# A change to a kernel

A Trainium2 kernel in Tile. Each change is traced through the code before it is run; then its result is given, and at the end why.

## The inputs

From the reference program:

~~~python
D_MODEL = 1024
BATCH = 1
SEQ = 1024
DEPTH = 1
RET_HEADS = 4
RET_HEAD_DIM = 128
RET_WIDTH = RET_HEADS * RET_HEAD_DIM
RET_CHUNK = 128
ROPE_BASE = 10000.0
SGU_GROUPS = 4
SGU_GROUP_DIM = 128
SGU_WIDTH = SGU_GROUPS * SGU_GROUP_DIM
SGU_CHUNK = 128
MIX_WIDTH = RET_WIDTH + SGU_WIDTH
PROJ_WIDTH = 4 * RET_WIDTH + 2 * SGU_WIDTH
D_FF = 2816
CONV_WIDTH = 3
EPS = 1e-6
kernel_name = "hymba_style_retention_sgu_convffn"
_first_inputs = setup_inputs
_narrow_inputs = setup_inputs
_drawn_inputs = setup_inputs
def setup_inputs(seed: int = 0) -> dict:
    key = jax.random.key(seed)
    ks = jax.random.split(key, 16)
    f32 = jnp.float32
    nrm = lambda k, shape, scale: jax.random.normal(k, shape, f32) * scale
    return {
        "x": nrm(ks[0], (BATCH, SEQ, D_MODEL), 1.0),
        "mix_norm_g": 1.0 + nrm(ks[1], (DEPTH, D_MODEL), 0.01),
        "w_in": nrm(ks[2], (DEPTH, D_MODEL, PROJ_WIDTH), D_MODEL ** -0.5),
        "ret_norm_g": 1.0 + nrm(ks[3], (DEPTH, RET_WIDTH), 0.01),
        "sgu_ln_g": 1.0 + nrm(ks[4], (DEPTH, SGU_GROUPS, SGU_GROUP_DIM), 0.01),
        "sgu_ln_b": nrm(ks[5], (DEPTH, SGU_GROUPS, SGU_GROUP_DIM), 0.01),
        "sgu_w_s": nrm(ks[6], (DEPTH, SGU_GROUPS, SGU_CHUNK, SGU_CHUNK), SGU_CHUNK ** -0.5),
        "sgu_b_s": 1.0 + nrm(ks[7], (DEPTH, SGU_GROUPS, SGU_CHUNK), 0.01),
        "w_out": nrm(ks[8], (DEPTH, MIX_WIDTH, D_MODEL), MIX_WIDTH ** -0.5),
        "ffn_norm_g": 1.0 + nrm(ks[9], (DEPTH, D_MODEL), 0.01),
        "w_up": nrm(ks[10], (DEPTH, D_MODEL, 2 * D_FF), D_MODEL ** -0.5),
        "conv_w": nrm(ks[11], (DEPTH, CONV_WIDTH, 2 * D_FF), CONV_WIDTH ** -0.5),
        "conv_b": nrm(ks[12], (DEPTH, 2 * D_FF), 0.01),
        "w_down": nrm(ks[13], (DEPTH, D_FF, D_MODEL), D_FF ** -0.5),
        "final_norm_g": 1.0 + nrm(ks[14], (D_MODEL,), 0.01),
    }
def setup_inputs(seed=0):
    import zlib
    import numpy as np
    out = dict(_first_inputs(seed))
    spreads = {}
    factors = {'mix_norm_g': 5.241,
     'ret_norm_g': 8.0,
     'sgu_ln_g': 8.0,
     'sgu_ln_b': 8.0,
     'sgu_b_s': 8.0,
     'ffn_norm_g': 8.0,
     'conv_b': 8.0,
     'final_norm_g': 5.738}
    for name, (base, spread) in spreads.items():
        noise = np.random.default_rng([zlib.crc32(name.encode()), seed]).standard_normal(out[name].shape)
        drawn = base * np.exp(spread * noise) if base else spread * noise
        out[name] = __import__('jax').numpy.asarray(drawn.astype(out[name].dtype))
    for name, factor in factors.items():
        out[name] = (out[name] * factor).astype(out[name].dtype)
    return out
def setup_inputs(seed=0):
    out = dict(_narrow_inputs(seed))
    wider = {'ret_norm_g': 8.2,
     'sgu_ln_g': 11.4,
     'sgu_ln_b': 10.43,
     'sgu_b_s': 8.06,
     'ffn_norm_g': 5.55,
     'conv_b': 5.52,
     'final_norm_g': 6.42}
    for name, times in wider.items():
        mean = out[name].mean()
        out[name] = (mean + times * (out[name] - mean)).astype(out[name].dtype)
    return out
def setup_inputs(seed=0):
    import zlib
    import numpy as np
    out = dict(_drawn_inputs(seed))
    spreads = {}
    factors = {}
    for name, (base, spread) in spreads.items():
        noise = np.random.default_rng([zlib.crc32(name.encode()), seed]).standard_normal(out[name].shape)
        drawn = base * np.exp(spread * noise) if base else spread * noise
        out[name] = __import__('jax').numpy.asarray(drawn.astype(out[name].dtype))
    for name, factor in factors.items():
        out[name] = (out[name] * factor).astype(out[name].dtype)
    return out
~~~

## The kernel

This version passes the check below.

~~~python
import math
from contextlib import ExitStack
import numpy as np
import concourse.bass as bass
import concourse.tile as tile
from concourse import mybir
from concourse._compat import with_exitstack
F32 = mybir.dt.float32
F32R = mybir.dt.float32r
AF = mybir.ActivationFunctionType
ALU = mybir.AluOpType
P = 128
D = 1024
S = 1024
KT = D // P
NCH = S // P
NH = 4
NG = 4
FF = 2816
FT = FF // P
HALF = 512
EPS = 1e-6
PAIR = (P, 2, HALF)
KH = FT // 2
NB = 4 * KH
def host_constants():
    f = np.float32
    half = P // 2
    inv = np.power(10000.0, -np.arange(half) / half).astype(f)
    ang = (np.arange(S, dtype=f)[:, None] * inv[None, :]).astype(f)
    cos, sin = np.cos(ang).astype(f), np.sin(ang).astype(f)
    cosT = np.concatenate([cos.T, cos.T], 0)
    sinT = np.concatenate([sin.T, -sin.T], 0)
    lg = np.log(f(1.0) - np.power(f(2.0), f(-5.0) - np.arange(NH, dtype=f))).astype(f)
    pos = np.arange(P, dtype=f)
    diff = pos[None, :] - pos[:, None]
    scale = f(P ** -0.5)
    dm = np.where(diff[None] >= 0, np.exp(lg[:, None, None] * np.maximum(diff, f(0))[None]), f(0)).astype(f)
    maskT = (dm * scale).transpose(1, 0, 2)
    kdec = (np.exp(lg[:, None] * (f(P) - f(1) - pos)[None]).astype(f) * scale).T
    qdec = np.exp(lg[:, None] * (pos + f(1))[None]).astype(f)
    cdec = np.exp(lg * f(P)).astype(f)
    tri = (pos[:, None] <= pos[None, :]).astype(f)
    return {
        "mq": np.ascontiguousarray(np.stack([maskT, np.broadcast_to(qdec[None], (P, NH, P))], 2).astype(f)),
        "rope": np.ascontiguousarray(np.stack([cosT, sinT], 1).astype(f)),
        "kdec": np.ascontiguousarray(kdec.astype(f)),
        "tri": tri,
        "ident": np.eye(P, dtype=f),
        "cdec": [float(c) for c in cdec],
    }
HC = host_constants()
VEC = {"g1": (0, 8), "g2": (8, 8), "gf": (16, 8), "gr": (24, 4), "lng": (28, 4), "kdec": (32, 4), "cw": (36, 132), "cb": (168, 44)}
NVEC = 212
@with_exitstack
def decoder_layer(ctx, tc, io, out):
    nc = tc.nc
    cp = ctx.enter_context(tc.tile_pool(name="cp", bufs=1))
    up = ctx.enter_context(tc.tile_pool(name="up", bufs=38))
    hp = ctx.enter_context(tc.tile_pool(name="hp", bufs=4))
    wp = ctx.enter_context(tc.tile_pool(name="wp", bufs=3))
    sp = ctx.enter_context(tc.tile_pool(name="sp", bufs=2))
    pp = ctx.enter_context(tc.tile_pool(name="pp", bufs=4, space=bass.MemoryType.PSUM))
    dp = ctx.enter_context(tc.tile_pool(name="dp", bufs=1, space=bass.MemoryType.DRAM))
    def U(name, dt=F32, shape=(P, 1024)):
        return up.tile(list(shape), dt, tag="u", name=name)
    def H(name, shape=(P, 512)):
        return hp.tile(list(shape), F32, tag="h", name=name)
    def A(name):
        return pp.tile([P, HALF], F32, tag="acc", name=name, bufs=5)
    def M(name, shape=(P, 512)):
        return pp.tile(list(shape), F32, tag="sm", name=name, bufs=3)
    def W(name):
        return wp.tile([P, 8, P], F32, tag="w", name=name, bufs=4)
    vec = cp.tile([P, NVEC], F32, name="vec")
    ident = cp.tile([P, P], F32, name="ident")
    ones = cp.tile([P, P], F32, name="ones")
    tri = cp.tile([P, P], F32, name="tri")
    epst = cp.tile([P, 1], F32, name="epst")
    mhalf = cp.tile([P, 8], F32, name="mhalf")
    rc1 = cp.tile([P, 8], F32, name="rc1")
    def V(key, j=None):
        o, n = VEC[key]
        return vec[:, o:o + n] if j is None else vec[:, o + j:o + j + 1]
    hs = lambda t, h: t[:, h * HALF:(h + 1) * HALF]
    cut = lambda n: slice(n * P, (n + 1) * P)
    def split_w(src, name, tile=None, eng=None):
        n = src.shape[1]
        if tile:
            wh, wl = tile(name + "h"), tile(name + "l")
        else:
            wh = wp.tile([P, 8, P], F32R, tag="wh", name=name + "h")
            wl = wp.tile([P, 8, P], F32R, tag="wl", name=name + "l")
        nc.scalar.activation(wh[:, :n], src, AF.Copy)
        (eng or nc.vector).tensor_tensor(wl[:, :n], src, wh[:, :n].bitcast(F32), ALU.subtract)
        return wh, wl
    def load_w(src, name, n=KT, tile=None):
        w = W(name)
        nc.sync.dma_start(w[:, :n], src)
        return split_w(w[:, :n], name, tile)
    def split(src, name):
        h, l = U(name + "h", F32R, src.shape), U(name + "l", F32R, src.shape)
        nc.scalar.activation(h, src, AF.Copy)
        nc.vector.tensor_tensor(l, src, h.bitcast(F32), ALU.subtract)
        return h, l
    def mm(ps, w, r):
        wh, wl = w
        n = len(r)
        for k in range(n):
            rh, rl = r[k]
            for t, (a, b) in enumerate(((wh, rh), (wh, rl), (wl, rh))):
                a = a[k] if isinstance(a, list) else a[:, k]
                nc.tensor.matmul(ps, a, b, start=(k == 0 and t == 0), stop=(k == n - 1 and t == 2))
    def product(ps, w, r, start):
        wh, wl = w
        n = len(r)
        todo = [(wh, k, b) for k in range(n) for b in r[k]] + [(wl, k, r[k][0]) for k in range(n)]
        for i, (a, k, b) in enumerate(todo):
            nc.tensor.matmul(ps, a[:, k], b, start=(start and i == 0), stop=(i == 3 * n - 1), skip_group_check=not start)
    def UW(name):
        return U(name, F32, (P, 8, P))
    class Unit:
        def __init__(u, ws, R, name, tile=W, kh=4):
            u.wa, u.wb = ws
            u.kh = kh
            u.a = [u.wa[:, o:o + kh] for o in (0, kh)] if not isinstance(u.wa, list) else u.wa
            u.R, u.name, u.tile = R, name, tile
        def sub(u, o, a, b, op=ALU.subtract, eng=None):
            (eng or nc.vector).tensor_tensor(o, a, b, op)
        def prep(u, src, key, eng=None):
            h, l = split_w(src, u.name + key, eng=eng)
            return [(h[:, o:o + u.kh], l[:, o:o + u.kh]) for o in range(0, src.shape[1], u.kh)]
        def prep_a(u, eng=None):
            u.La = u.prep(u.wa, "a", eng)
        def sums_s(u, eng=None):
            k = u.kh
            u.s = s = u.tile(u.name + "s")[:, :2 * k]
            u.sub(s[:, :k], u.wb[:, :k], u.wb[:, k:], ALU.add, eng)
            u.sub(s[:, k:], s[:, :k], u.a[0], eng=eng)
        def split_s(u):
            u.Ls = u.prep(u.s, "b")
        def prep_s(u):
            u.sums_s()
            u.split_s()
        def sums_t(u, eng=None):
            k = u.kh
            u.t = t = u.tile(u.name + "t")[:, :2 * k]
            u.sub(t[:, k:], u.a[1], u.s[:, k:], eng=eng)
            u.sub(t[:, :k], u.a[0], u.wb[:, :k], eng=eng)
        def split_t(u):
            u.Lt = u.prep(u.t, "c")
        def prep_t(u):
            u.sums_t()
            u.split_t()
        def prep_b(u):
            u.Lb = u.prep(u.wb[:, u.kh:], "d")[0]
        def m1(u, bank=A):
            u.X = bank(u.name + "X")
            product(u.X, u.La[0], u.R["R11"], True)
        def n1(u):
            u.s1 = H(u.name + "p1")
            nc.scalar.activation(u.s1, u.X, AF.Copy)
        def m2(u):
            u.Z = A(u.name + "Z")
            product(u.Z, u.La[1], u.R["R21"], True)
        def n2(u):
            u.ra = U(u.name + "ra")
            u.sub(hs(u.ra, 0), u.Z, u.s1, ALU.add)
        def m5(u):
            u.Y = A(u.name + "Y")
            product(u.Y, u.Ls[0], u.R["T1"], True)
        def n5(u):
            u.s5 = H(u.name + "p5")
            nc.scalar.activation(u.s5, u.Y, AF.Copy)
        def m6(u):
            product(u.X, u.Ls[1], u.R["T2"], False)
        def n6(u):
            u.s6 = H(u.name + "p6")
            nc.scalar.activation(u.s6, u.X, AF.Copy)
        def m3(u):
            product(u.Y, u.Lt[1], u.R["R22"], False)
        def n3(u):
            u.sub(hs(u.ra, 1), u.Y, u.s6, ALU.add)
        def m7(u):
            product(u.X, u.Lt[0], u.R["T3"], False)
        def n7(u):
            u.rb = U(u.name + "rb")
            u.sub(hs(u.rb, 1), u.X, u.s5, ALU.add)
        def m4(u):
            product(u.X, u.Lb, u.R["T4"], False)
        def n4(u):
            nc.scalar.activation(hs(u.rb, 0), u.X, AF.Copy)
        def p(u, i, *k):
            getattr(u, f"m{i}")(*k)
            getattr(u, f"n{i}")()
    def load_pair(srcs, name, tile=W):
        ws = [tile(f"{name}w{j}")[:, :src.shape[1]] for j, src in enumerate(srcs)]
        for w, src in zip(ws, srcs):
            nc.sync.dma_start(w, src)
        return ws
    def finish(u):
        u.prep_s()
        u.p(5)
        u.p(6)
        u.prep_t()
        u.p(3)
        u.p(7)
        u.prep_b()
        u.p(4)
        return u.ra, u.rb
    def unit(srcs, R, name):
        u = Unit(load_pair(srcs, name), R, name)
        u.prep_a()
        u.p(1)
        u.p(2)
        return finish(u)
    def block(R, key, parts):
        R[key] = []
        for j, p in enumerate(parts):
            h, l = split(p, f"{key}{j}")
            R[key] += [(h[:, m], l[:, m]) for m in range(p.shape[1])]
    def sub2(eng, o, a, b):
        for j in range(2):
            eng.tensor_tensor(o[j], a[j], b[j], ALU.subtract)
    def both(us, *names):
        for n in names:
            for u in us:
                u.p(n) if isinstance(n, int) else getattr(u, n)()
    wk = [H(f"wk0{j}", (P, 4, P)) for j in range(2)]
    wq, wsv = W("wq0"), W("wsv0")
    wv, wg = UW("wv0"), UW("wg0")
    raw = [[U(f"x{half}{j}", F32, PAIR) for j in range(4)] for half in range(2)]
    r11, r21, r12, r22 = raw[0][:2], raw[0][2:], raw[1][:2], raw[1][2:]
    nc.vector.memset(ones, 1.0)
    nc.vector.memset(epst, EPS)
    nc.vector.memset(mhalf, -0.5)
    with tc.manual_schedule(engines={mybir.EngineType.SP}):
        def ldx(half, j):
            nc.sync.dma_start(raw[half][j], io["xT"][:, 2 * j:2 * j + 2, half * HALF:(half + 1) * HALF])
        nc.sync.dma_start(vec, io["vec"])
        nc.sync.dma_start(wk[0], io["w_in"][:, 4, :4])
        ldx(0, 0)
        ldx(0, 1)
        nc.sync.dma_start(wk[1], io["w_in"][:, 4, 4:])
        nc.sync.dma_start(wv, io["w_in"][:, 8])
        ldx(0, 2)
        ldx(0, 3)
        nc.sync.dma_start(wsv, io["w_in"][:, 20])
        ldx(1, 0)
        ldx(1, 1)
        nc.sync.dma_start(wq, io["w_in"][:, 0])
        ldx(1, 2)
        ldx(1, 3)
        nc.sync.dma_start(wg, io["w_in"][:, 12])
    R = {k: [] for k in ("R11", "R21", "T1", "T2", "R22", "T3", "T4")}
    def hi_lo(key, t, j=None):
        h, l = [U(f"{key}{len(R[key])}{i}", F32R, PAIR) for i in "hl"]
        if j is None:
            nc.scalar.activation(h, t, AF.Copy)
            nc.vector.tensor_tensor(l, t, h.bitcast(F32), ALU.subtract)
        else:
            for m in range(2):
                nc.scalar.activation(h[:, m], t[:, m], AF.Identity, scale=V("g1", 2 * j + m))
            for m in range(2):
                nc.vector.scalar_tensor_tensor(l[:, m], t[:, m], V("g1", 2 * j + m), h[:, m].bitcast(F32), ALU.mult, ALU.subtract)
        R[key] += [(h[:, m], l[:, m]) for m in range(2)]
    def gain(t, j, pool):
        for m in range(2):
            if pool:
                nc.gpsimd.tensor_scalar(t[:, m], t[:, m], V("g1", 2 * j + m), None, ALU.mult)
            else:
                nc.scalar.activation(t[:, m], t[:, m], AF.Identity, scale=V("g1", 2 * j + m))
    a0, b0 = us = [Unit([wk, wq], R, "A0"), Unit([wv, wg], R, "B0", UW)]
    g0 = Unit([wsv, None], R, "G0")
    def split_a(u, j):
        h, l = split_w(u.a[j], f"{u.name}a{j}")
        u.La += [(h, l)]
    def sub(o, a, b):
        nc.vector.tensor_tensor(o, a, b, ALU.subtract)
    xn = []
    ss1 = sp.tile([P, 8], F32, tag="ss", name="ss1")
    def load_xn(a, b):
        for n in range(a, b):
            xn.append(U(f"xn{n}"))
            nc.sync.dma_start(xn[n], io["xN"][:, n])
    def squares(a, b):
        for n in range(a, b):
            nc.scalar.activation(xn[n], xn[n], AF.Square, accum_out=ss1[:, n:n + 1])
    with tc.manual_schedule(engines={mybir.EngineType.PE, mybir.EngineType.DVE, mybir.EngineType.Activation}):
        a0.La = []
        split_a(a0, 0)
        hi_lo("R11", r11[0], 0)
        hi_lo("R11", r11[1], 1)
        for j in range(2):
            gain(r11[j], j, True)
        a0.m1()
        split_a(a0, 1)
        b0.prep_a()
        b0.m1()
        hi_lo("R21", r21[0], 2)
        a0.n1()
        hi_lo("R21", r21[1], 3)
        a0.m2()
        g0.prep_a()
        b0.n1()
        b0.m2()
        gain(r12[0], 0, False)
        nc.vector.tensor_tensor(r11[0], r12[0], r11[0], ALU.subtract)
        a0.n2()
        gain(r12[1], 1, False)
        g0.m1(M)
        nc.vector.tensor_tensor(r11[1], r12[1], r11[1], ALU.subtract)
        hi_lo("T1", r11[0])
        b0.n2()
        a0.sums_s()
        hi_lo("T1", r11[1])
        g0.n1()
        g0.m2()
        a0.split_s()
        gain(r22[0], 2, False)
        a0.m5()
        gain(r22[1], 3, False)
        b0.sums_s()
        g0.n2()
        load_xn(0, 3)
        sub(r11[0], r22[0], r11[0])
        b0.split_s()
        sub(r11[1], r22[1], r11[1])
        a0.n5()
        b0.m5()
        for j in range(2):
            hi_lo("T2", r11[j])
        for j in range(2):
            nc.gpsimd.tensor_tensor(r12[j], r22[j], r12[j], ALU.subtract)
        b0.n5()
        a0.m6()
        hi_lo("R22", r22[0])
        a0.sums_t(nc.gpsimd)
        hi_lo("R22", r22[1])
        b0.m6()
        b0.sums_t(nc.gpsimd)
        a0.split_t()
        b0.split_t()
        for j in range(2):
            gain(r21[j], 2 + j, False)
        sub2(nc.gpsimd, r21, r21, r11)
        a0.n6()
        b0.n6()
        a0.m3()
        b0.m3()
        hi_lo("T3", r12[0])
        hi_lo("T3", r12[1])
        a0.n3()
        a0.m7()
        a0.prep_b()
        b0.n3()
        hi_lo("T4", r21[0])
        b0.m7()
        a0.n7()
        hi_lo("T4", r21[1])
        b0.prep_b()
        a0.m4()
        b0.n7()
        squares(0, 3)
        b0.m4()
        a0.n4()
        b0.n4()
    load_xn(3, NCH)
    rope = [U("cosR"), U("sinR")]
    nc.sync.dma_start(ident, io["ident"])
    for j in range(2):
        nc.sync.dma_start(rope[j], io["rope"][:, j])
    nc.sync.dma_start(tri, io["tri"])
    early = [(u.ra, u.rb) for u in us]
    def rstd_columns(ss, width, name):
        n = ss.shape[1]
        ms = sp.tile([P, 8], F32, tag="ms", name=name + "ms")
        nc.vector.tensor_scalar(ms[:, :n], ss, 1.0 / width, EPS, ALU.mult, ALU.add)
        rc = sp.tile([P, 8], F32, tag="rc", name=name + "rc")
        nc.gpsimd.tensor_tensor(rc[:, :n], ms[:, :n], mhalf[:, :n], ALU.pow)
        return rc
    squares(3, NCH)
    nc.vector.tensor_copy(rc1, rstd_columns(ss1, D, "r1"))
    rb1 = U("rb1")
    dg = U("dg", F32, (P, 8, P))
    nc.vector.tensor_tensor(dg, ident.unsqueeze(1).to_broadcast([P, 8, P]), rc1.unsqueeze(2).to_broadcast([P, 8, P]), ALU.mult)
    for half in range(2):
        ps = M(f"r1bc{half}")
        nc.tensor.matmul(ps, ones, dg[:, half * 4:(half + 1) * 4], start=True, stop=True)
        nc.scalar.activation(hs(rb1, half), ps, AF.Copy)
    for j in range(2):
        nc.vector.tensor_tensor(rope[j], rope[j], rb1, ALU.mult)
    mixd = dp.tile([P, 8, S], F32, name="mixd")
    chunks = lambda t: t.rearrange("p (n c) -> p n c", c=P)
    def rotate(t, b):
        nc.vector.tensor_tensor(b[0:64], t[64:128], rope[1][64:128], ALU.mult)
        nc.vector.tensor_tensor(b[64:128], t[0:64], rope[1][0:64], ALU.mult)
        nc.vector.tensor_tensor(t, t, rope[0], ALU.mult)
        nc.gpsimd.tensor_tensor(t, t, b, ALU.add)
    def small4(name, f, n=4):
        ps = M(name, (P, 4, P))
        for j in range(n):
            f(ps[:, j], j)
        return ps
    def mixed(half):
        cols = slice(half * HALF, (half + 1) * HALF)
        rows = [(0, 2), (4, 6), (2, 3), (6, 7)]
        ld = [U(f"mr{half}{a}", F32, (P, b - a, HALF)) for a, b in rows]
        for t, (a, b) in zip(ld, rows):
            nc.sync.dma_start(t, mixd[:, a:b, cols])
        res = []
        for t, (a, b) in zip(ld, rows):
            hi, lo = split(t, f"mx{half}{a}")
            res += [(hi[:, m], lo[:, m]) for m in range(b - a)]
        return res
    MIX = [0, 1, 4, 5, 2, 6, 3, 7]
    for h in range(NH):
        hc = sp.tile([P, 4, P], F32, tag="hc", name=f"hc{h}")
        nc.sync.dma_start(hc[:, 0:2], io["mq"][:, h])
        kT, qT = early[0] if h == 0 else unit([io["w_in"][:, 4 + h], io["w_in"][:, h]], R, f"A{h}")
        kn, sT = U(f"kn{h}", F32, (P, 8, P)), U(f"sT{h}", F32, (P, 8, P))
        rotate(kT, kn.rearrange("p a b -> p (a b)"))
        rotate(qT, sT.rearrange("p a b -> p (a b)"))
        for half in range(2):
            pk = small4(f"pk{h}{half}", lambda o, j: nc.tensor.transpose(o, kT[:, cut(half * 4 + j)], ident))
            nc.scalar.activation(kn[:, half * 4:half * 4 + 4], pk, AF.Identity, scale=V("kdec", h))
        for half in range(2):
            ps = small4(f"pS{h}{half}", lambda o, j: nc.tensor.matmul(o, kT[:, cut(half * 4 + j)], qT[:, cut(half * 4 + j)], start=True, stop=True))
            nc.vector.tensor_tensor(sT[:, half * 4:half * 4 + 4], ps, hc[:, 0].unsqueeze(1).to_broadcast([P, 4, P]), ALU.mult)
        qd = chunks(qT)
        nc.gpsimd.tensor_tensor(qd, qd, hc[:, 1].unsqueeze(1).to_broadcast([P, 8, P]), ALU.mult)
        vT, sg = early[1] if h == 0 else unit([io["w_in"][:, 8 + h], io["w_in"][:, 12 + h]], R, f"B{h}")
        v = chunks(vT)
        pv = [small4(f"pv{h}{half}", lambda o, j: nc.tensor.transpose(o, vT[:, cut(half * 4 + j)], ident)) for half in range(2)]
        for half in range(2):
            nc.vector.tensor_tensor(v[:, half * 4:half * 4 + 4], pv[half], rc1[:, half * 4:half * 4 + 4].unsqueeze(2).to_broadcast([P, 4, P]), ALU.mult)
        nc.vector.tensor_tensor(sg, sg, rb1, ALU.mult)
        nc.scalar.activation(sg, sg, AF.Silu)
        pkv = [small4(f"pkv{h}{half}", lambda o, j: nc.tensor.matmul(o, kn[:, half * 4 + j], v[:, half * 4 + j], start=True, stop=True), 4 - half) for half in range(2)]
        st = kn
        for n in range(NCH - 1):
            src = pkv[n // 4][:, n % 4]
            if n == 0:
                nc.vector.tensor_copy(st[:, 0], src)
            else:
                nc.vector.scalar_tensor_tensor(st[:, n], st[:, n - 1], HC["cdec"][h], src, ALU.mult, ALU.add)
        ss = sp.tile([P, 8], F32, tag="ss", name=f"oss{h}")
        def attend(n):
            def f(o, j):
                nc.tensor.matmul(o, sT[:, n + j], v[:, n + j], start=True, stop=(n + j == 0))
                if n + j:
                    nc.tensor.matmul(o, qd[:, n + j], st[:, n + j - 1], start=False, stop=True)
            return f
        pos = [small4(f"po{h}{half}", attend(half * 4)) for half in range(2)]
        for half, po in enumerate(pos):
            lo = half * 4
            on = sT[:, lo:lo + 4]
            for j in range(4):
                nc.scalar.activation(on[:, j], po[:, j], AF.Square, accum_out=ss[:, lo + j:lo + j + 1])
            rc = rstd_columns(ss[:, lo:lo + 4], P, f"o{h}{half}")
            nc.vector.tensor_tensor(on, po, rc[:, :4].unsqueeze(2).to_broadcast([P, 4, P]), ALU.mult)
            pt = small4(f"pt{h}{half}", lambda o, j: nc.tensor.transpose(o, on[:, j], ident))
            nc.vector.scalar_tensor_tensor(hs(sg, half), pt.rearrange("p a b -> p (a b)"), V("gr", h), hs(sg, half), ALU.mult, ALU.mult)
        if h < NH - 1:
            nc.sync.dma_start(mixd[:, h], sg)
        g = h
        ws, cb = hc[:, 2], hc[:, 3]
        nc.sync.dma_start(ws, io["wsT"][:, g])
        nc.gpsimd.tensor_tensor(ws, ws, tri, ALU.mult)
        lb = sp.tile([P, P], F32, tag="lb", name=f"lb{g}", bufs=1)
        nc.sync.dma_start(lb, io["lnb"][g].partition_broadcast(P))
        nc.sync.dma_start(cb, io["bs"][g].partition_broadcast(P))
        pc = M(f"pc{g}", (P, P))
        nc.tensor.matmul(pc, lb, ws, start=True, stop=True)
        nc.vector.tensor_tensor(cb, pc, cb, ALU.add)
        if g:
            svT, u = unit([io["w_in"][:, 20 + g], io["w_in"][:, 16 + g]], R, f"G{g}")
        else:
            g0.wb = W("G0w1")
            nc.sync.dma_start(g0.wb, io["w_in"][:, 16])
            svT, u = finish(g0)
        if g == NG - 1:
            mx = [mixed(0), None]
            direct = [split(sg, "mx3")]
        nc.vector.tensor_tensor(u, u, rb1, ALU.mult)
        nc.scalar.activation(u, u, AF.Gelu)
        sv = chunks(svT)
        pt = [small4(f"psv{g}{half}", lambda o, j: nc.tensor.transpose(o, svT[:, cut(half * 4 + j)], ident)) for half in range(2)]
        bst = sp.tile([P, 8, 6], F32, tag="bst", name=f"bst{g}")
        mv = sp.tile([P, 8, 2], F32, tag="mv", name=f"mv{g}")
        for n in range(NCH):
            nc.scalar.activation(sv[:, n], pt[n // 4][:, n % 4], AF.Gelu, scale=rc1[:, n:n + 1])
        for n in range(NCH):
            nc.vector.bn_stats(bst[:, n], sv[:, n])
            nc.vector.bn_aggr(mv[:, n], bst[:, n])
        rv = rstd_columns(mv[:, :, 1], 1.0, f"v{g}")
        for n in range(NCH):
            nc.vector.tensor_scalar(sv[:, n], sv[:, n], mv[:, n, 0:1], rv[:, n:n + 1], ALU.subtract, ALU.mult)
        if g == NG - 1:
            mx[1] = mixed(1)
        pm = [small4(f"pmx{g}{half}", lambda o, j: nc.tensor.matmul(o, sv[:, half * 4 + j], ws, start=True, stop=True)) for half in range(2)]
        for half in range(2):
            m = sv[:, half * 4:half * 4 + 4]
            nc.vector.scalar_tensor_tensor(m, pm[half], V("lng", g), cb.unsqueeze(1).to_broadcast([P, 4, P]), ALU.mult, ALU.add)
            (nc.gpsimd if g < NG - 1 else nc.vector).tensor_tensor(hs(u, half), hs(svT, half), hs(u, half), ALU.mult)
        if g < NG - 1:
            nc.sync.dma_start(mixd[:, 4 + g], u)
    class Norm:
        def __init__(u, parts, name):
            u.parts, u.name, u.n = parts, name, parts[0].shape[1]
        def columns(u):
            nb = u.n // P
            pc = M(u.name + "pc", (P, nb))
            for j in range(nb):
                for i, t in enumerate(u.parts):
                    nc.tensor.matmul(pc[:, j:j + 1], t[:, cut(j)], ones[:, :1], start=(i == 0), stop=(i == len(u.parts) - 1))
            rc = sp.tile([P, 8], F32, tag="rc", name=u.name + "rc")
            nc.scalar.activation(rc[:, :nb], pc, AF.Sqrt, scale=1.0 / D, bias=epst)
            nc.vector.reciprocal(rc[:, :nb], rc[:, :nb])
            u.dg = H(u.name + "dg")[:, :u.n].rearrange("p (a b) -> p a b", b=P)
            nc.vector.tensor_tensor(u.dg, ident.unsqueeze(1).to_broadcast([P, nb, P]), rc[:, :nb].unsqueeze(2).to_broadcast([P, nb, P]), ALU.mult)
        def spread(u):
            u.rs = M(u.name)[:, :u.n]
            nc.tensor.matmul(u.rs, ones, u.dg, start=True, stop=True)
            return u.rs
    x2d = dp.tile([P, 8, S], F32, name="x2d")
    direct.append(split(u, "mx7"))
    for half in range(2):
        mx[half] += [tuple(hs(t, half) for t in d) for d in direct]
    R = {}
    sqs = [H(f"sq{th}") for th in range(2)]
    xr = [{}, {}]
    wo = {}
    KEEP = (0, 1, 4, 5, 6, 7)
    ORDER = [6, 7, 4, 5, 2, 3]
    Ur = lambda name: U(name, F32R, (P, 8, P))
    class Out:
        def __init__(u, th, n):
            u.th, u.n, u.cols = th, n, slice(th * HALF, (th + 1) * HALF)
            u.w = wo.pop(n) if n in wo else load_w(io["w_out"][:, n], f"wo{th}{n}", tile=Ur if th == 0 and n in KEEP[2:] else None)
            if th == 0 and n in KEEP:
                wo[n] = u.w
            if n % 2 == 0:
                t = U(f"xr{th}{n}", F32, PAIR)
                nc.sync.dma_start(t, io["xT"][:, n:n + 2, u.cols])
                xr[th][n // 2] = t
        def product(u):
            u.ps = A(f"po{u.th}{u.n}")
            mm(u.ps, [[t[:, k] for k in MIX] for t in u.w], mx[u.th])
        def residual(u):
            u.y = xr[u.th][u.n // 2][:, u.n % 2]
            nc.vector.tensor_tensor(u.y, u.ps, u.y, ALU.add)
            if u.n % 2:
                nc.sync.dma_start(x2d[:, u.n - 1:u.n + 1, u.cols], xr[u.th][u.n // 2])
        def square(u):
            u.sq = sqs[u.th] if u.n == 0 else H(f"xq{u.th}{u.n}")
            nc.scalar.activation(u.sq, u.y, AF.Square)
        def add(u):
            if u.n:
                nc.vector.tensor_tensor(sqs[u.th], sqs[u.th], u.sq, ALU.add)
        def all(u):
            for f in (u.product, u.residual, u.square, u.add):
                f()
    def prescaled(th):
        return [U(f"nx{th}{j}", F32, PAIR) for j in range(4)]
    def prescale(nx, th, n):
        nc.scalar.activation(nx[n // 2][:, n % 2], xr[th][n // 2][:, n % 2], AF.Identity, scale=V("g2", n))
    def scale(eng, t, rs):
        eng.tensor_tensor(t, t, rs.unsqueeze(1).to_broadcast(list(PAIR)), ALU.mult)
    for th, n in [(0, 0), (0, 1), (1, 0), (1, 1)]:
        Out(th, n).all()
    for n in range(2, 8):
        Out(0, n).all()
    nx0 = prescaled(0)
    for n in range(8):
        prescale(nx0, 0, n)
    with tc.manual_schedule(engines={mybir.EngineType.PE}):
        Out(1, ORDER[0]).all()
        nr = Norm([sqs[0]], "r20")
        nr.columns()
        Out(1, ORDER[1]).all()
        rs = nr.spread()
    for t in nx0:
        scale(nc.vector, t, rs)
    r11, r21 = nx0[:2], nx0[2:]
    block(R, "R11", r11)
    block(R, "R21", r21)
    for n in ORDER[2:3]:
        Out(1, n).all()
    us = u0, u1 = [Unit(load_pair([io["w_up"][:, i], io["w_up"][:, FT + i]], f"u{i}", UW), R, f"u{i}", UW) for i in range(2)]
    for u in us:
        h, l = split(u.wa, u.name + "a")
        u.La = [(h[:, o:o + 4], l[:, o:o + 4]) for o in (0, 4)]
    for n in ORDER[3:]:
        Out(1, n).all()
    nx1 = prescaled(1)
    for n in [0, 1] + ORDER:
        prescale(nx1, 1, n)
    u2 = Unit(load_pair([io["w_up"][:, 2], io["w_up"][:, FT + 2]], "u2"), R, "u2")
    u2.prep_a()
    both(us, "prep_s", "sums_t")
    r12, r22 = nx1[:2], nx1[2:]
    R["T1"] = []
    with tc.manual_schedule(engines={mybir.EngineType.PE, mybir.EngineType.DVE}):
        u0.p(1)
        u0.p(2)
        nr = Norm([sqs[1]], "r21")
        nr.columns()
        u1.p(1)
        rs = nr.spread()
        rsb = H("rsb")
        nc.scalar.activation(rsb, rs, AF.Copy)
        for j in range(2):
            scale(nc.vector, r12[j], rs)
            nc.vector.tensor_tensor(r11[j], r12[j], r11[j], ALU.subtract)
        u1.p(2)
        for j in range(2):
            h, l = split(r11[j], f"T1{j}")
            R["T1"] += [(h[:, m], l[:, m]) for m in range(2)]
        for j in range(2):
            scale(nc.gpsimd, r22[j], rsb)
            nc.vector.tensor_tensor(r11[j], r22[j], r11[j], ALU.subtract)
        u2.p(1, M)
        u2.p(2)
        both(us, 5)
        R["T2"] = []
        for j in range(2):
            h, l = split(r11[j], f"T2{j}")
            R["T2"] += [(h[:, m], l[:, m]) for m in range(2)]
    sub2(nc.gpsimd, r12, r22, r12)
    both(us, 6)
    block(R, "R22", r22)
    both(us, "split_t", 3)
    sub2(nc.gpsimd, r21, r21, r11)
    block(R, "T3", r12)
    both(us, 7)
    block(R, "T4", r21)
    both(us, "prep_b", 4)
    early = [(u.ra, u.rb) for u in us]
    BLK = {k: i for i, k in enumerate(("R11", "R21", "R22", "T1", "T3", "T4", "T2"))}
    gb = dp.tile([P, 7, KH, HALF], F32, name="gb")
    sd = dp.tile([P, 2, NB, P], F32, name="sd")
    halves = lambda t: t.rearrange("p (a b) -> p a b", b=HALF)
    def taps(r, i):
        t = U(f"cv{i}")
        nc.scalar.activation(t, r, AF.Identity, scale=V("cw", 88 + i), bias=V("cb", i))
        nc.vector.scalar_tensor_tensor(t[:, 1:], r[:, :S - 1], V("cw", 44 + i), t[:, 1:], ALU.mult, ALU.add)
        nc.vector.scalar_tensor_tensor(t[:, 2:], r[:, :S - 2], V("cw", i), t[:, 2:], ALU.mult, ALU.add)
        return t
    g = {}
    def conv(ra, rb, i):
        a = taps(ra, i)
        nc.scalar.activation(a, a, AF.Silu)
        b = taps(rb, FT + i)
        (nc.gpsimd if i < 2 else nc.vector).tensor_tensor(a, a, b, ALU.mult)
        g[i] = halves(a)
    def blocks_of(j):
        e, o = g.pop(2 * j), g.pop(2 * j + 1)
        nc.sync.dma_start(gb[:, 0, j], e[:, 0])
        nc.sync.dma_start(gb[:, 1:3, j], o)
        for x, y, z in ((e[:, 0], e[:, 1], e[:, 0]), (e[:, 1], o[:, 1], e[:, 1]), (o[:, 1], o[:, 1], e[:, 0]), (o[:, 0], o[:, 0], o[:, 1])):
            nc.gpsimd.tensor_tensor(x, y, z, ALU.subtract)
        nc.sync.dma_start(gb[:, 3:5, j], e)
        nc.sync.dma_start(gb[:, 5:7, j], o)
    class Up(Unit):
        def __init__(u, i):
            u.i = i
            super().__init__(load_pair([io["w_up"][:, j] for j in (i, FT + i)], f"u{i}"), R, f"u{i}")
            u.prep_a()
    KEY = {1: "R11", 2: "R21", 5: "T1", 6: "T2", 7: "T3", 4: "T4", 3: "R22"}
    SEQ = [2, 1, 5, 6, 7, 4, 3]
    wd = io["w_down"]
    SRC = {1: (wd[:, 0, 0],), 2: (wd[:, 0, 1],), 4: (wd[:, 1, 1],), 5: (wd[:, 1, 0], wd[:, 1, 1]),
           6: (sd[:, 0], wd[:, 0, 0]), 7: (wd[:, 0, 0], wd[:, 1, 0]), 3: (wd[:, 0, 1], sd[:, 1])}
    act = {i: [] for i in SEQ}
    wts = {i: [] for i in SEQ}
    def load_act(i, j):
        n = min(2, KH - 2 * j)
        src = gb[:, BLK[KEY[i]], 2 * j:2 * j + n]
        if n == 2:
            h, l = [U(f"g{i}{j}{x}", F32R, PAIR) for x in "hl"]
        else:
            e = U(f"g{i}{j}e", F32R, PAIR)
            h, l = e[:, :1], e[:, 1:]
        x = l.bitcast(F32)
        nc.sync.dma_start(x, src)
        nc.scalar.activation(h, x, AF.Copy)
        nc.vector.tensor_tensor(l, x, h.bitcast(F32), ALU.subtract)
        act[i] += [(h[:, m], l[:, m]) for m in range(n)]
    def last_act(i, x):
        e = U(f"g{i}e", F32R, PAIR)
        nc.scalar.activation(e[:, 0], x, AF.Copy)
        nc.vector.tensor_tensor(e[:, 1], x, e[:, 0].bitcast(F32), ALU.subtract)
        act[i].append((e[:, 0], e[:, 1]))
    def load_wt(i, t):
        lo, n = 8 * t, min(8, NB - 8 * t)
        raw = []
        for m, src in enumerate(SRC[i]):
            raw.append(W(f"wd{i}{t}{m}")[:, :n])
            nc.sync.dma_start(raw[-1], src[:, lo:lo + n])
        w = raw[0]
        if len(raw) == 2:
            nc.vector.tensor_tensor(w, w, raw[1], ALU.add if i == 5 else ALU.subtract)
            if i in (5, 6):
                nc.sync.dma_start(sd[:, i - 5, lo:lo + n], w)
        big = t % 2 == 0 or i == 3
        h, l = split_w(w, f"wd{i}{t}", tile=(lambda name: U(name, F32R, (P, 8, P))) if big else None)
        wts[i] += [(h[:, m], l[:, m]) for m in range(n)]
    x2 = [None] * 8
    def load_x2(n):
        x2[n] = U(f"x2{n}")
        nc.sync.dma_start(x2[n], x2d[:, n])
    def down(ps, i, p, start, ks, stop, cols=slice(0, HALF)):
        first = start
        todo = [(k, s) for k in ks for s in range(2)] + [(k, 2) for k in ks]
        for n, (k, s) in enumerate(todo):
            w, r = wts[i][p * KH + k], act[i][k]
            nc.tensor.matmul(ps, w[s // 2], r[s % 2][:, cols], start=first, stop=stop and n == len(todo) - 1, skip_group_check=True)
            first = False
    def acc(n, half, ps):
        o = hs(x2[n], half)
        nc.vector.tensor_tensor(o, ps, o, ALU.add)
    PREP = {2: [(load_act, j) for j in range(5)]}
    for i in SEQ[1:]:
        PREP[i] = [f for j in range(6) for f in ((load_act, j), (load_wt, j))]
        if i == 1:
            PREP[i] = [f for f in PREP[i] if f != (load_act, 5)]
    def prep(i, n):
        for f, j in PREP[i][:n]:
            f(i, j)
        PREP[i] = PREP[i][n:]
    def pair(u, ahead):
        u.p(1)
        ahead(1)
        u.p(2)
        u.sums_s()
        u.split_s()
        ahead(2)
        u.p(5)
        ahead(3)
        u.p(6)
        u.sums_t()
        u.split_t()
        ahead(4)
        u.p(3)
        u.prep_b()
        ahead(5)
        u.p(7)
        ahead(6)
        u.p(4)
    for i, (ra, rb) in enumerate(early):
        conv(ra, rb, i)
    blocks_of(0)
    conv(*finish(u2), 2)
    for i in range(3, FT - 1):
        conv(*unit([io["w_up"][:, i], io["w_up"][:, FT + i]], R, f"u{i}"), i)
        if i % 2:
            blocks_of(i // 2)
    last = Up(FT - 1)
    def ahead(j):
        if j in (1, 2, 3, 4, 5):
            prep(2, 1)
        if j == 4:
            load_wt(2, 0)
        if j == 5:
            load_wt(2, 1)
        if j == 6:
            prep(1, 1)
    pair(last, ahead)
    load_wt(2, 2)
    prep(1, 1)
    load_x2(0)
    load_x2(2)
    conv(last.ra, last.rb, FT - 1)
    e, o = g[FT - 2], g[FT - 1]
    last_act(2, o[:, 0])
    for t in range(3, 6):
        load_wt(2, t)
    last1 = U("g1e", F32R, PAIR)
    nc.scalar.activation(last1[:, 0], e[:, 0], AF.Copy)
    nc.vector.tensor_tensor(last1[:, 1], e[:, 0], last1[:, 0].bitcast(F32), ALU.subtract)
    blocks_of(KH - 1)
    X = [None] * 4
    with tc.manual_schedule(engines={mybir.EngineType.PE}):
        Z = [M(f"dZ{p}") for p in range(3)] + [A("dZ3")]
        for p in range(4):
            down(Z[p], 2, p, True, range(KH - 1), False)
            prep(1, 1)
        for p in range(4):
            down(Z[p], 2, p, False, [KH - 1], True)
            if p:
                load_x2(2 * p + 2) if p < 3 else None
            acc(2 * p, 0, Z[p])
        prep(1, 20)
        act[1].append((last1[:, 0], last1[:, 1]))
        for i, nxt in zip(SEQ[1:-1], SEQ[2:]):
            for p in range(4):
                prep(nxt, 3)
                if i in (1, 6, 7, 4):
                    if i == 1:
                        X[p] = A(f"dX{p}")
                        load_x2(2 * p + 1)
                    ps = X[p]
                else:
                    ps = M(f"dY{i}{p}")
                down(ps, i, p, i in (1, 5), range(KH), True)
                for n, half in {1: [(0, 0)], 5: [(0, 1), (1, 1)], 6: [(0, 1)], 7: [(1, 1)], 4: [(1, 0)]}[i]:
                    acc(2 * p + n, half, ps)
    sq = U("sq3")
    class Block:
        def __init__(u, b0, nb):
            u.blk, u.nb, u.key, u.n, u.t = slice(b0, b0 + nb), nb, b0, 0, None
        def square(u, n, add=True):
            u.t = H(f"x3q{u.key}{n}")[:, :u.nb] if u.n else sq[:, u.blk]
            nc.scalar.activation(u.t, x2[n][:, u.blk], AF.Square)
            if add and u.n:
                nc.vector.tensor_tensor(sq[:, u.blk], sq[:, u.blk], u.t, ALU.add)
            u.n += 1
        def norm(u, last=False):
            u.nr = Norm([sq[:, u.blk]] + [u.t] * last, f"r3{u.key}")
            u.nr.columns()
        def store(u, n):
            y = x2[n][:, u.blk]
            nc.vector.scalar_tensor_tensor(y, y, V("gf", n), u.nr.rs, ALU.mult, ALU.mult)
            nc.sync.dma_start(out[:, n, u.blk], y)
    with tc.manual_schedule(engines={mybir.EngineType.PE, mybir.EngineType.DVE, mybir.EngineType.Activation}):
        ba, bb, bc = Block(0, HALF), Block(HALF, 256), Block(HALF + 256, 256)
        todo = [lambda n=n: ba.square(n) for n in range(8)]
        todo += [lambda n=n: bb.square(n) for n in (1, 3, 5, 7)]
        todo += [ba.norm, lambda: ba.nr.spread()]
        todo += [lambda n=n: ba.store(n) for n in range(8)]
        todo += [lambda n=n: bc.square(n) for n in (1, 3, 5, 7)]
        for s, b in enumerate((bb, bc)):
            for p in range(4):
                ps = A(f"dQ{s}{p}")[:, :256]
                down(ps, 3, p, True, range(KH), True, slice(s * 256, s * 256 + 256))
                y = x2[2 * p][:, b.blk]
                nc.vector.tensor_tensor(y, ps, y, ALU.add)
                b.square(2 * p, 4 * s + p < 7)
                if s and p == 1:
                    bb.norm()
                if s and p == 2:
                    bb.nr.spread()
                    for n in range(0, 8):
                        bb.store(n)
                k = 4 * s + p
                for f in todo[len(todo) * k // 7:len(todo) * (k + 1) // 7]:
                    f()
        bc.norm(True)
        bc.nr.spread()
        for n in range(8):
            bc.store(n)
def kernel(**inputs):
    import concourse.bacc as bacc
    from concourse.bass_utils import run_bass_kernel_spmd
    a = {k: np.asarray(v) for k, v in inputs.items()}
    c = np.ascontiguousarray
    def cols(w, kt):
        j = w.shape[1] // P
        return c(w.reshape(kt, P, j, P).transpose(1, 2, 0, 3))
    def per_part(v):
        return v.reshape(-1, P).T
    x = a["x"][0]
    vec = np.concatenate([
        per_part(a["mix_norm_g"][0]), per_part(a["ffn_norm_g"][0]), per_part(a["final_norm_g"]),
        per_part(a["ret_norm_g"][0]), per_part(a["sgu_ln_g"][0]), HC["kdec"],
        per_part(a["conv_w"][0]), per_part(a["conv_b"][0])], axis=1)
    arrays = {
        "xT": c(x.T.reshape(KT, P, S).transpose(1, 0, 2)),
        "xN": c(x.reshape(NCH, P, D).transpose(1, 0, 2)),
        "w_in": cols(a["w_in"][0], KT),
        "w_out": cols(a["w_out"][0], KT),
        "w_up": cols(a["w_up"][0], KT),
        "w_down": c(cols(a["w_down"][0], FT).reshape(P, 4, 2, FT // 2, 2, P).transpose(0, 2, 4, 1, 3, 5).reshape(P, 2, 2, NB, P)),
        "vec": c(vec),
        "wsT": c(a["sgu_w_s"][0].transpose(2, 0, 1)),
        "lnb": c(a["sgu_ln_b"][0]),
        "bs": c(a["sgu_b_s"][0]),
        **{k: HC[k] for k in ("rope", "mq", "tri", "ident")},
    }
    nc = bacc.Bacc("TRN2", target_bir_lowering=False, num_devices=1)
    io = {k: nc.dram_tensor(f"in_{k}", v.shape, F32, kind="ExternalInput").ap() for k, v in arrays.items()}
    out = nc.dram_tensor("out_0", (P, KT, S), F32, kind="ExternalOutput").ap()
    with tile.TileContext(nc, schedule_with_timeline_sim=True) as tc:
        decoder_layer(tc, io, out)
    r = run_bass_kernel_spmd(nc, [{f"in_{k}": v for k, v in arrays.items()}], core_ids=[0])
    o = r.results[0]["out_0"]
    return c(o.transpose(2, 1, 0).reshape(1, S, D))
~~~

## The check

Each version is built for the chip and then run in the instruction-level simulator with its race detector on. The run must end, and the outputs must be finite and agree with the reference within bounds. A version can fail by a data race, a semaphore race, a deadlock, NaN or inf, wrong values, a read of memory that it has not written, or a refusal by the build. The simulator fills memory that was never written with NaN and refuses most reads of bytes that still belong to an earlier tile. Tile gives a tile its slot at its first write; tiles of one tag take their slots in the order in which the code first writes them, while other ready work may be reordered; a deadlock over slots is found when the kernel is built. The race detector takes semaphore waits and drains, with what follows from them, as order. Queue order serves between TensorE's matmuls and transposes, except in the row-tile case below; on another engine it does not order a compute instruction's write after an earlier compute instruction's read, whatever the distance. It also counts as data races, when nothing orders them, two engines on one PSUM bank and 32-partition quadrant, reads included; two matmuls from different row tiles of one tiling mode into one bank and quadrant; and two Pool instructions in which different Q7 cores both read or both write the same 16 partitions, the cores being counted from each operand's start partition. A wait on an engine's compute instruction covers its earlier compute instructions. Most reads of SBUF or PSUM bytes last written under another tensor's name are refused, padding included.

## Change 1, to the kernel above

~~~diff
--- before.py
+++ after.py
@@ -639,7 +639,6 @@
     early = [(u.ra, u.rb) for u in us]
     BLK = {k: i for i, k in enumerate(("R11", "R21", "R22", "T1", "T3", "T4", "T2"))}
     gb = dp.tile([P, 7, KH, HALF], F32, name="gb")
-    sd = dp.tile([P, 2, NB, P], F32, name="sd")
     halves = lambda t: t.rearrange("p (a b) -> p a b", b=HALF)
     def taps(r, i):
         t = U(f"cv{i}")
@@ -668,10 +667,11 @@
             super().__init__(load_pair([io["w_up"][:, j] for j in (i, FT + i)], f"u{i}"), R, f"u{i}")
             u.prep_a()
     KEY = {1: "R11", 2: "R21", 5: "T1", 6: "T2", 7: "T3", 4: "T4", 3: "R22"}
-    SEQ = [2, 1, 5, 6, 7, 4, 3]
+    SEQ = [2, 1, 5, 6, 3, 7, 4]
     wd = io["w_down"]
-    SRC = {1: (wd[:, 0, 0],), 2: (wd[:, 0, 1],), 4: (wd[:, 1, 1],), 5: (wd[:, 1, 0], wd[:, 1, 1]),
-           6: (sd[:, 0], wd[:, 0, 0]), 7: (wd[:, 0, 0], wd[:, 1, 0]), 3: (wd[:, 0, 1], sd[:, 1])}
+    a1, a2, b1, b2 = [wd[:, i, j] for i in range(2) for j in range(2)]
+    SRC = {1: [a1], 2: [a2], 4: [b2], 5: [b1, b2], 6: [a1], 3: [a2], 7: [a1, b1]}
+    sums = {}
     act = {i: [] for i in SEQ}
     wts = {i: [] for i in SEQ}
     def load_act(i, j):
@@ -699,12 +699,16 @@
             raw.append(W(f"wd{i}{t}{m}")[:, :n])
             nc.sync.dma_start(raw[-1], src[:, lo:lo + n])
         w = raw[0]
-        if len(raw) == 2:
-            nc.vector.tensor_tensor(w, w, raw[1], ALU.add if i == 5 else ALU.subtract)
-            if i in (5, 6):
-                nc.sync.dma_start(sd[:, i - 5, lo:lo + n], w)
-        big = t % 2 == 0 or i == 3
-        h, l = split_w(w, f"wd{i}{t}", tile=(lambda name: U(name, F32R, (P, 8, P))) if big else None)
+        if i == 5:
+            sums[t] = U(f"ds{t}", F32, (P, 8, P))
+        if i in (5, 6, 3):
+            s = sums[t][:, :n]
+            x, y, op = {5: (w, raw[-1], ALU.add), 6: (s, w, ALU.subtract), 3: (w, s, ALU.subtract)}[i]
+            nc.vector.tensor_tensor(s, x, y, op)
+            w = s
+        elif i == 7:
+            nc.vector.tensor_tensor(w, w, raw[1], ALU.subtract)
+        h, l = split_w(w, f"wd{i}{t}", tile=(lambda name: U(name, F32R, (P, 8, P))) if i == 2 and t % 2 == 0 or i == SEQ[-1] and t < 4 else None)
         wts[i] += [(h[:, m], l[:, m]) for m in range(n)]
     x2 = [None] * 8
     def load_x2(n):
@@ -796,15 +800,15 @@
         for i, nxt in zip(SEQ[1:-1], SEQ[2:]):
             for p in range(4):
                 prep(nxt, 3)
-                if i in (1, 6, 7, 4):
+                if i in (1, 6, 7):
                     if i == 1:
                         X[p] = A(f"dX{p}")
                         load_x2(2 * p + 1)
                     ps = X[p]
                 else:
                     ps = M(f"dY{i}{p}")
-                down(ps, i, p, i in (1, 5), range(KH), True)
-                for n, half in {1: [(0, 0)], 5: [(0, 1), (1, 1)], 6: [(0, 1)], 7: [(1, 1)], 4: [(1, 0)]}[i]:
+                down(ps, i, p, i in (1, 5, 3), range(KH), True)
+                for n, half in {1: [(0, 0)], 5: [(0, 1), (1, 1)], 6: [(0, 1)], 3: [(0, 1)], 7: [(1, 1)]}[i]:
                     acc(2 * p + n, half, ps)
     sq = U("sq3")
     class Block:
@@ -824,28 +828,25 @@
             nc.vector.scalar_tensor_tensor(y, y, V("gf", n), u.nr.rs, ALU.mult, ALU.mult)
             nc.sync.dma_start(out[:, n, u.blk], y)
     with tc.manual_schedule(engines={mybir.EngineType.PE, mybir.EngineType.DVE, mybir.EngineType.Activation}):
-        ba, bb, bc = Block(0, HALF), Block(HALF, 256), Block(HALF + 256, 256)
-        todo = [lambda n=n: ba.square(n) for n in range(8)]
-        todo += [lambda n=n: bb.square(n) for n in (1, 3, 5, 7)]
-        todo += [ba.norm, lambda: ba.nr.spread()]
-        todo += [lambda n=n: ba.store(n) for n in range(8)]
-        todo += [lambda n=n: bc.square(n) for n in (1, 3, 5, 7)]
-        for s, b in enumerate((bb, bc)):
-            for p in range(4):
-                ps = A(f"dQ{s}{p}")[:, :256]
-                down(ps, 3, p, True, range(KH), True, slice(s * 256, s * 256 + 256))
-                y = x2[2 * p][:, b.blk]
-                nc.vector.tensor_tensor(y, ps, y, ALU.add)
-                b.square(2 * p, 4 * s + p < 7)
-                if s and p == 1:
-                    bb.norm()
-                if s and p == 2:
-                    bb.nr.spread()
-                    for n in range(0, 8):
-                        bb.store(n)
-                k = 4 * s + p
-                for f in todo[len(todo) * k // 7:len(todo) * (k + 1) // 7]:
-                    f()
+        ba, bb, bc = Block(HALF, HALF), Block(0, 256), Block(256, 256)
+        def squares(b, ns):
+            return [lambda n=n: b.square(n) for n in ns]
+        def stores(b, ns):
+            return [lambda n=n: b.store(n) for n in ns]
+        even = range(0, 8, 2)
+        todo = [squares(ba, range(4)) + squares(bb, even), squares(ba, range(4, 8)) + squares(bc, even),
+                [ba.norm], [lambda: ba.nr.spread()] + stores(ba, range(2)), stores(ba, range(2, 6)),
+                [bb.norm] + stores(ba, range(6, 8)), [lambda: bb.nr.spread()] + stores(bb, range(8)), []]
+        for k in range(8):
+            s, p = divmod(k, 4)
+            b = (bb, bc)[s]
+            ps = X[p][:, b.blk]
+            down(ps, 4, p, False, range(KH), True, b.blk)
+            y = x2[2 * p + 1][:, b.blk]
+            nc.vector.tensor_tensor(y, ps, y, ALU.add)
+            b.square(2 * p + 1, k < 7)
+            for f in todo[k]:
+                f()
         bc.norm(True)
         bc.nr.spread()
         for n in range(8):
~~~

### Trace

1. Hunks in order.
- The DRAM tile `sd` goes.
- `SEQ` becomes `[2, 1, 5, 6, 3, 7, 4]`. `SRC` reads only `w_down` quarters, and a dict `sums` appears.
- `load_wt`: the sum lives in a "u" tile `ds{t}` and is rewritten in place for 6 and 3. Splits go to "u" only for product 2 with even t and product 4 with t<4, otherwise to "wh"/"wl" (3 slots each).
- Product loop: 3 joins with its own "sm" bank, and 4 leaves.
- Tail: product 4 goes into `X[p]` in halves of 256 columns, with blocks `ba` 512..1023, `bb` 0..255, `bc` 256..511. The `dQ` banks go.

2. Weight algebra. The old operands were S5=b1+b2, S6=S5-a1, 7: a1-b1, 3: a2-S6. The new code has `5: (w, raw[-1], ALU.add)` = b1+b2 and `6: (s, w, ALU.subtract)` = S5-a1. It then has `3: (w, s, ALU.subtract)` = a2-S6. For 6 and 3 only one raw tile is loaded, and `s` holds the previous value because 5, 6, 3 are prepared in that order. Product 7 still subtracts raw[1]. For t=5, n=min(8,44-40)=4, and `sums[t][:, :n]` is written and read over the same 4 blocks. Values agree.

3. Can the in-place update overtake a reader? The split of S5 reads `s` on Activation and Vector, and the write for 6 is a Vector op on the same tile. Both are accesses to a named tile, so Tile records the write-after-read and waits for the Activation reader. The removed `sd` round trip took its write and read with it; no other reader of `sd` remains.

4. Output algebra. X holds P1, then P1+P6, then P1+P6+P7. (0,0) gets P2+P1. (0,1) gets P5, P1+P6, P3: with i=3 `start` is true in `dY3{p}`, so X is untouched by P3. (1,1) gets P5 and P1+P6+P7. (1,0) gets P1+P6+P7+P4 in the tail, through `x2[2 * p + 1][:, b.blk]` with b.blk in columns 0..511. These are the old sums.

5. Does accumulation into half a bank hold? Product 1 starts with `first_mm` over all 512 columns of X[p], setting the bits; nothing else starts a group in those four banks. The Trainium skill's PSUM page says that a matmul without `first_mm` adds where the bit is set and that Vector reads leave bits alone. So columns 0..255 at k=0..3 and 256..511 at k=4..7 both add. The Vector read of X[0] at k=0 and the Tensor write of its other half at k=4 share a bank; both name tile `dX0`, and same-bank pairs of two engines are serialized.

6. PSUM slots. "acc" has 5: four X plus dZ3. "sm" has 3: dZ0..2, dY5, dY3, then ba pc, ba rs, bb pc, bb rs, bc pc, bc rs. At k=5, `bb.norm` takes a third bank while ba rs serves stores 6 and 7. bb rs at k=6 takes a freed one. bc pc takes a slot freed by ba rs or bb pc. No cycle.

7. "wh"/"wl" with three slots is the risky place. Product i uses weight indices 11p..11p+10: p=0 t0,t1; p=1 t1,t2; p=2 t2,t3,t4; p=3 t4,t5. With all six in wh, t3 takes t0's slot after p=0, t4 takes t1's after p=1, and p=2 has exactly t2,t3,t4. t5 takes t2's slot after p=2, and p=3 runs. The next product's t0 waits for t3, free after p=2, and Tensor needs it only afterwards. A middle product such as 6 therefore turns over.

8. The start of the tail differs: after `pair`, `prep(1, 1)` performs load_wt(1,0), now in wh. First-write order is 2t1, 1t0, 2t3, 2t5, 1t1. 2t1 is held until index 10, i.e. the second Z round at p=0; 1t0 until `down` of product 1. Does 2t5 find a slot before the first round's p=3, which reads indices 33..42 (t4,t5)? 2t3 covers 24..31, read only in the first round's p=2; index 32 is t4, in "u". So 2t5 gets 2t3's slot after that p=2, for both wh and wl. Then 1t1 takes 2t1's slot after round two p=0, and 1t2 takes 2t5's after p=3. Tight, yet no cycle. 2t5's split is coded before the manual region and waits for a matmul within it; only the PE order is fixed there, and no printed line makes that matmul wait for the split.

9. "w" has 4 slots. Its order follows the wh order. For product 7, raw0 of t0..t2 may sit waiting, with t3 needing two; these wait on product 3's weights, which come earlier in every tag. A suspected hold against current weights is absent.

10. "u" has 38 slots. Each product's activations take 11 tiles.
- Product 1 with prep 5: 11+11+8 x2+6 sums=36; the same for 5/6 and 6/3.
- Product 3 with prep 7: 36 or fewer.
- Product 7 with prep 4: 11+11+8+8 weights=38, with sums already dead.
- `sq` is first written at k=0 of the tail, after product 7: 11+8+8+1=28.

During Z: act2 11, weights 6, act1 up to 11, x2 4, plus two conv tiles: 34.

11. Prep counts: lists of 12 items are drained by 4 calls of 3 for nxt = 5, 6, 3, 7, 4. Product 1's eleven items are drained by `prep(1, 20)`, then `last1` is appended as act k=10. wts reach 44 entries in t order.

12. Tail squares. bb: k=0 `square(1)` writes `sq[:, 0:256]` first (n=0), then evens, then 3,5,7 by k=3; normed at k=5. ba: n=0..7 in todo[0] and todo[1], half 1 of every x2 already final; normed at k=2, stores 0-1, 2-5, 6-7. bc: evens after k=1 write `sq[:, 256:512]` first, odds at k=4..7. The last is not added but passed as `u.t` to `norm(True)`. Each column is squared eight times once and stored after its own norm. Stores of bb at k=6 scale columns 0..255 only; bc squares read 256..511. H (4 slots) frees after each Vector add, and dg after spread.

13. Names and operands: the redefined `squares` is used only after the old one's last call; lambdas bind n, and b by parameter. Vector ops read one PSUM input each. N=256 slices stay in one bank.

14. Weighing: no wrong sum, unwritten read or unordered access was found. The riskiest place is 2t5 in "wh"; it closes because the first Z round's p=2, `range(KH - 1)`, is 2t3's last use. What remains is the exactly full 38 slots and the tight wh ring. The forecast is a pass, with a slot deadlock as the residual risk.

Verdict before the run: it passes the check (chance of passing: 82 in 100).

### Result

The version passed the check.

## Why change 1 passed

A near version deadlocked:

~~~text
DeadlockException: Deadlock detected!
Tile wd23h_6349 (needed by I-6351, InstActivation from kernel.py::94) is waiting for a slot of tag 'wh' of pool 'wp' (bufs=3); all of that tag's slots are held by wd10h_6326, wd21h_6282, wd22h_6320.
Tile wd120_6518 (needed by I-6519, InstDMACopy from kernel.py::700) is waiting for a slot of tag 'w' of pool 'wp' (bufs=4); all of that tag's slots are held by wd110_6447, wd230_6347, wd240_6353, wd250_6359.
If the tiles on a line above must be live at the same time, raise bufs= for their tag or give some of them another tag.
  line 885, in kernel: with tile.TileContext(nc, schedule_with_timeline_sim=True) as tc:
~~~

From that version to this one:

~~~diff
--- before.py
+++ after.py
@@ -709,5 +709,5 @@
         elif i == 7:
             nc.vector.tensor_tensor(w, w, raw[1], ALU.subtract)
-        h, l = split_w(w, f"wd{i}{t}", tile=(lambda name: U(name, F32R, (P, 8, P))) if i == SEQ[-1] else None)
+        h, l = split_w(w, f"wd{i}{t}", tile=(lambda name: U(name, F32R, (P, 8, P))) if i == 2 and t % 2 == 0 or i == SEQ[-1] and t < 4 else None)
         wts[i] += [(h[:, m], l[:, m]) for m in range(n)]
     x2 = [None] * 8
~~~

The place most likely to break is tag "wh" (three slots) while product 2 runs. The code's order of first writes is 2t0, 2t1, 2t2, 1t0, 2t3, 2t4, 2t5. Each of product 2's four values of p reads 11 weight blocks, and the first Z round stops at `range(KH - 1)`. So 2t1 (indices 8 to 15) stays live for index 10 until the second round.

In the near version only `i == SEQ[-1]` goes to "u". After the first round's p=0, 1t0 takes 2t0's slot. The message then shows wd10h, wd21h and wd22h holding all three, with wd23h waiting. Round one's p=2 reads 22 to 31, which needs 2t3. 2t2 frees no earlier than that matmul, 2t1 only in round two, and 1t0 only in product 1. `manual_schedule` keeps PE in that order, so the cycle is closed. The "w" line follows from it: wd230, wd240 and wd250 wait to be split.

This version's `i == 2 and t % 2 == 0` moves 2t0, 2t2 and 2t4 to "u". "wh" then sees 2t1, 1t0, 2t3, 2t5. 2t3 (24 to 31) ends with round one's p=2, and 2t5 takes its slot before p=3 reads 40 to 42. `t < 4` limits product 4 to 8 "u" tiles: 11+11+8+8=38. The rule is slot assignment at first write, which comes from the task's checker rules.

On a chip. No chip run of this version is shown, and a pass in the simulator leaves that open.

The trace in hindsight. Step 8 decided it: it listed 2t1, 1t0, 2t3, 2t5, 1t1, and found that 2t5 takes 2t3's slot after the first round's p=2. The recount agrees (24 to 31, then 33 to 42). Step 7's middle-product turnover and step 10's 38 also recount. Step 9 closes the "w" tag by assertion (`earlier in every tag`) rather than by a run of its slots; the pass settles that the build finds no slot cycle. It also settles that the exactly full "u" tag builds.

To carry over. When a change moves weight tiles between tags, list that tag's first writes in code order, prefetched tiles of the next product included, and check that each new one has a slot whose last reader comes, in the fixed PE order, before the matmul that needs it. A loop that postpones one index to a second round prolongs the tile holding that index.
